# A change to a kernel

A Trainium2 kernel in raw Bass. Each change is traced through the code before it is run; then its result is given, and at the end why.

## The inputs

From the reference program:

~~~python
D_MODEL = 1024
BATCH = 1
SEQ = 256
DEPTH = 2
MEM_LEN = 256
EPS = 1e-6
RW_HEAD = 64
RW_HEADS = D_MODEL // RW_HEAD
RW_DECAY_LORA = 64
RW_AAA_LORA = 64
RW_MV_LORA = 32
RW_GN_EPS = 64e-5
GDN_HEAD = 128
GDN_HEADS = D_MODEL // GDN_HEAD
GDN_CONV = 4
GDN_CHUNK = 64
MLA_HEADS = 8
MLA_HEAD = D_MODEL // MLA_HEADS
MLA_Q_RANK = 256
MLA_KV_RANK = 256
IDX_HEADS = 8
IDX_HEAD = 64
TOPK_MAX = 256
Q_BLOCK = 128
XA_HEADS = 4
XA_HEAD = D_MODEL // XA_HEADS
D_FF = 2816
N_EXPERTS = 8
TOP_K = 2
D_FF_EXPERT = 3584
N_DENSE = (DEPTH + 1) // 2
N_MOE = DEPTH // 2
A_SPLITS = (D_MODEL, D_MODEL, D_MODEL, RW_DECAY_LORA, RW_AAA_LORA)
B_SPLITS = (3 * D_MODEL, GDN_HEADS, GDN_HEADS)
C_SPLITS = (MLA_Q_RANK, MLA_KV_RANK, IDX_HEAD, IDX_HEADS)
A_IN = sum(A_SPLITS)
B_IN = sum(B_SPLITS)
C_IN = sum(C_SPLITS)
G_IN = 3 * D_MODEL
D_IN = A_IN + B_IN + C_IN + G_IN
kernel_name = 'hybrid_rwkv7_gdn_dsa_moe_block'
~~~

The reference program's inputs, by name, type and shape:

~~~text
x: float32 [1, 256, 1024]
mem: float32 [1, 256, 1024]
norm_mix: float32 [2, 1024]
w_in: float32 [2, 1024, 9944]
rw_mu: float32 [2, 3200]
rw_w0: float32 [2, 1024]
rw_w2: float32 [2, 64, 1024]
rw_a0: float32 [2, 1024]
rw_a2: float32 [2, 64, 1024]
rw_k_k: float32 [2, 1024]
rw_k_a: float32 [2, 1024]
rw_r_k: float32 [2, 16, 64]
rw_gn_g: float32 [2, 1024]
rw_gn_b: float32 [2, 1024]
rw_v0: float32 [1, 1024]
rw_v1: float32 [1, 1024, 32]
rw_v2: float32 [1, 32, 1024]
gdn_conv: float32 [2, 4, 3072]
gdn_A_log: float32 [2, 8]
gdn_dt_bias: float32 [2, 8]
gdn_norm_g: float32 [2, 128]
mla_q_norm: float32 [2, 256]
mla_w_uq: float32 [2, 256, 1024]
mla_kv_norm: float32 [2, 256]
mla_w_uk: float32 [2, 256, 8, 128]
mla_w_uv: float32 [2, 256, 8, 128]
idx_w_q: float32 [2, 256, 512]
idx_k_g: float32 [2, 64]
idx_k_b: float32 [2, 64]
w_mix_out: float32 [2, 1024, 1024]
mem_norm: float32 [1024]
norm_xattn: float32 [2, 1024]
xa_w_q: float32 [2, 1024, 1024]
xa_w_kv: float32 [2, 1024, 2048]
xa_w_o: float32 [2, 1024, 1024]
norm_ffn: float32 [2, 1024]
ffn_w_gate: float32 [1, 1024, 2816]
ffn_w_up: float32 [1, 1024, 2816]
ffn_w_down: float32 [1, 2816, 1024]
moe_router: float32 [1, 1024, 8]
moe_w_gate: float32 [1, 8, 1024, 3584]
moe_w_up: float32 [1, 8, 1024, 3584]
moe_w_down: float32 [1, 8, 3584, 1024]
final_norm: float32 [1024]
~~~

## The kernel

This version passes the check below. Parts that the changes do not touch are left out, as marked.

~~~python
import itertools
import math
from contextlib import ExitStack
import numpy as np
import concourse.bass as bass
from concourse import mybir
F32 = mybir.dt.float32
F32R = mybir.dt.float32r
ALU = mybir.AluOpType
ACT = mybir.ActivationFunctionType
AX = mybir.AxisListType
P = 128
D = 1024
T = 256
LAYERS = 2
KT = D // P
# ... lines 17 to 20 left out
RW_PAIRS = D // P
GN_EPS = 64e-5
GH = D // P
# ... lines 24 to 27 left out
A_IN, B_IN = 3 * D + 128, 3 * D + 16
# ... lines 29 to 31 left out
SLOT = 2048
MIX_SLOTS = 4
TAPS = 260
# ... lines 35 to 77 left out
SEMS = ("in_dma par_dma mem_dma wl_dma slot0 slot1 slot2 slot3 slot4 slot5 weights_used "
        "dve_step act_step norm_ss norm_ms norm_sd rout_dma norm_xn norm_x0 norm_r norm_T feat_ready feat_half x_new "
        "x_hi x_lo mix_hi mix_lo proj_full proj_evac raw_free gate_sig rkv_ready vlow_full vlow vres_full vres_sig vres_done "
# ... lines 81 to 87 left out
        "w_hi w_lo wb_used f_hi act_f ffn_full silu act_t f_lo rt_full rt_d rt_e "
        "mo_xT mo_tok mo_m mo_A mo_yb mo_g0 mo_xg mo_used mo_act mo_tr mo_ah mo_al "
        "mo_gat mo_GA mo_gtr mo_GT mo_y mo_sc mo_x").split()
class Counter:
# ... lines 92 to 101 left out
    def need(self, name, k=1, spare=0, view=None):
        n = self.seen[name, view] = self.seen.get((name, view), 0) + k
        return self._at(name, n - spare) if n > spare else None
    def skip(self, name, k, view=None):
        self.seen[name, view] = self.seen.get((name, view), 0) + k
# ... lines 107 to 115 left out
def build(nc, x, mem, consts, params, w_in, w2, a2, v1, v2, w_uq, w_uk, w_uv, w_qI, w_mix, xa_q, xa_kv, xa_o,
          ff_g, ff_u, ff_d, router, me_g, me_u, me_d, final_norm, v_first, out):
    ctx = ExitStack()
    with ctx:
        def sb(name, shape):
            return ctx.enter_context(nc.sbuf_tensor(name, shape, F32))
        S = {n: ctx.enter_context(nc.semaphore(n)) for n in SEMS}
        bank = [ctx.enter_context(nc.psum_tensor(f"bank{i}", [P, 512], F32)) for i in range(8)]
        xt = sb("xt", [P, TT, D])
        feat = sb("feat", [P, KT, T])
        memf = sb("memf", [P, KT, T])
        cs = sb("cs", [P, NCONST])
        par = sb("par", [P, LAYERS, NPAR])
        RINGF = MIX_SLOTS * SLOT + 27 * TAPS
        ring = sb("ring", [P, RINGF])
        ring_end = nc.sbuf_base
        wl = sb("wl", [P, D])
# ... lines 133 to 139 left out
        arena = sb("arena", [P, MIXF])
        arena_end = nc.sbuf_base
        at = 0
        def rounded(name, start):
            return nc.alloc_sbuf_tensor_at(name, [P, SLOT], F32R, offset=arena_end - 4 * (MIXF - start))
# ... lines 145 to 150 stand in the diff
            v = buf[:, start:start + math.prod(shape)]
            names = "abcd"[:len(shape)]
            if len(shape) > 1:
                v = v.rearrange(f"p ({' '.join(names)}) -> p {' '.join(names)}", **dict(zip(names, shape)))
            return v
        def area(*shape):
            nonlocal at
            v = view(arena, at, *shape)
            at += math.prod(shape)
# ... lines 160 to 162 left out
        xn = view(arena, NORM_AT, TT, D)
        sqj = view(arena, NORM_AT + TT * D, D)
        rkv = area(24, T)
        qkv = view(ring, MIX_SLOTS * SLOT, 27, TAPS)
# ... lines 167 to 230 left out
        vt = area(TT, D)
# ... lines 232 to 236 left out
        at = NORM_AT + TT * D + D
        kf_x, vt_x = area(KT, T), area(TT, D)
        at = 0
        def parts(*shape):
            a = area(math.prod(shape)).bitcast(mybir.dt.bfloat16)
            return [view(a, i * math.prod(shape), *shape) for i in range(2)]
# ... lines 243 to 248 left out
        at = NORM_AT + TT * D + D
        xtok = view(area(2 * D).bitcast(BF16), 0, 2, TT, D)
# ... lines 251 to 264 left out
        def b4(ap, n=4):
            return ap.unsqueeze(1).to_broadcast([ap.shape[0], n, ap.shape[1]])
        def bk(i, lo=0, w=512):
            return bank[i][:, lo:lo + w]
        def bk4(i):
            return bank[i][:, :].rearrange("p (a b) -> p a b", a=4)
        def slot_ap(s):
            return ring[:, s * SLOT:(s + 1) * SLOT]
# ... lines 273 to 292 left out
        def woven(main, other, side, n, ahead=lambda k: True, skip=0):
            for k, _ in enumerate(main):
                if ahead(k):
                    fill(side, n)
                if k >= skip:
# ... lines 298 to 328 left out
        def col_chunk(w, c0, n=512):
            k = w.shape[0] // P
            return [(0, (k, n), rows(w)[:, :, c0:c0 + n], 0, P)]
        def half_chunk(w, c0, h):
            return [(0, (4, 512), rows(w)[:, 4 * h:4 * h + 4, c0:c0 + 512], 0, P)]
        def mix_chunks(l):
            w = w_in[l]
            for i in range(12):
                yield col_chunk(w, 256 * i, 256)
            yield [(0, (8, 128), rows(w)[:, :, 3 * D:3 * D + 128], 0, P)]
            if l:
                yield [(0, (8, 32), rows(v1[l - 1]), 0, P), (256, (1, D), v2[l - 1].unsqueeze(1), 0, 32)]
            for i in range(12):
                yield col_chunk(w, A_IN + 256 * i, 256)
            yield [(0, (8, 16), rows(w)[:, :, A_IN + 3 * D:A_IN + 3 * D + 16], 0, P)]
            for i in range(4):
                yield col_chunk(w, G0 + 256 * i, 256)
            for i in range(4):
                yield col_chunk(w, G0 + D + 256 * i, 256)
            for i in range(2):
                yield col_chunk(w, C0 + 256 * i, 256)
            kc = rows(w)[:, :, C0 + 512:C0 + 576]
            yield [(0, (8, 128), kc, 0, P), (1024, (8, 8), rows(w)[:, :, C0 + 576:C0 + 584], 0, P)]
            for i in range(4):
                yield col_chunk(xa_kv[l], 256 * i, 256)
            for w_ in (w_uq[l], w_uk[l], w_uv[l]):
                yield [(0, (2, D), rows(w_), 0, P)]
            yield [(0, (2, 512), rows(w_qI[l]), 0, P)]
# ... lines 357 to 363 stand in the diff
                yield col_chunk(xa_q[l], 256 * i, 256)
            for i in range(4):
                yield half_chunk(xa_o[l], 512 * (i // 2), i % 2)
        def ffn_chunks(g, u, d, n):
            for f in range(0, n, 256):
                w = 256
                yield col_chunk(g, f, w)
                yield col_chunk(u, f, w)
                yield [(0, (w // P, D), rows(d[f:f + w]), 0, P)]
# ... lines 373 to 377 left out
        def down_chunks(n, e):
            f = n % STEPS * FE_STEP
            for h in range(2):
                yield view_of((2, D)), rows(me_d[0, e, f + 256 * h:f + 256 * h + 256])
# ... lines 382 to 400 left out
        def view_of(shape):
            return lambda b: view(ring, b * FFN_SLOT, *shape)
        class Stream:
            def __init__(self):
                self.n, self.last, self.count = 0, {}, [0] * MIX_SLOTS
            def next(self, slots):
                s = self.pos % slots
                self.pos += 1
# ... lines 409 to 412 left out
            def phase(self):
                self.pos = 0
        sp_s, pe_s = Stream(), Stream()
# ... lines 416 to 436 left out
        def side_banks(l):
# ... lines 438 to 442 left out
            for n, units in enumerate(tiles):
                k = next(k for k, e in enumerate(ends) if starts[n] < e)
                b = 3 if free[k] and banks and banks[-1][0] == 7 and starts[n + 1] <= ends[k] else 7
                banks.append((b, last.get(b)))
# ... lines 447 to 450 left out
        def _(sp):
# ... lines 452 to 454 left out
            def load(chunk, slots, rounds=0):
# ... lines 456 to 458 left out
                landed[s] += 16 * sum(1 + (src.shape[-1] < shape[1]) for _, shape, src, _, _ in chunk)
                mix_due.append(landed[s])
                for col, shape, src, p0, np_ in chunk:
                    dst = slot_ap(s)[p0:p0 + np_, col:col + math.prod(shape)].rearrange("p (k n) -> p k n", k=shape[0])
                    sp.dma_start(dst[:, :, 0:src.shape[-1]], src).then_inc(S[f"slot{s}"], 16)
                    if src.shape[-1] < shape[1]:
                        sp.dma_start(dst[:, :, src.shape[-1]:], src).then_inc(S[f"slot{s}"], 16)
            nff = [0]
            def ring_free(l, base):
                n = nff[0]
                b = ff_slot(n)
                if n - base >= FFN_BUFS:
                    sp.wait_ge(S["w_lo"], n - FFN_BUFS + 1)
                elif b < MIX_SLOTS:
# ... lines 473 to 477 left out
                ffn_due.append(landed[b])
                return b
            for l in range(LAYERS):
                sp_s.phase()
                if l:
                    sp.wait_ge(S["w_lo"], nff[0])
                for i, ch in enumerate(mix_chunks(l)):
# ... lines 485 to 487 left out
                    if not l and i == MIX_SLOTS:
                        sp.dma_start(rout[:, :, :], rows(router)).then_inc(S["rout_dma"], 16)
                    if i == MIX_SLOTS:
# ... lines 491 to 496 left out
                    load(ch, MIX_SLOTS)
                base = nff[0]
                if l == 0:
                    for ch in ffn_chunks(ff_g[0], ff_u[0], ff_d[0], FF):
                        b = ring_free(0, base)
                        for _, shape, src, _, _ in ch:
                            sp.dma_start(view(ring, b * FFN_SLOT, *shape), src).then_inc(S[f"slot{b}"], 16)
            def load_moe(chunks):
                for dst, src in chunks:
                    b = ring_free(1, base)
                    sp.dma_start(dst(b), src).then_inc(S[f"slot{b}"], 16)
            for n in range(NE * STEPS):
                load_moe(moe_chunks(n, n // STEPS))
                if n == 0:
                    sp.wait_ge(S["x_new"], 20)
                    sp.dma_start(memf[:, 0:4, :].rearrange("p a b -> p (a b)"),
# ... lines 513 to 516 left out
            for t in range(TT):
# ... lines 518 to 520 left out
                sp.dma_start(out[t * P:(t + 1) * P, :], yflat[:, t * D:(t + 1) * D]).then_inc(S["in_dma"], 16)
            sp.wait_ge(S["in_dma"], 48)
        @block.tensor
        def _(pe):
# ... lines 525 to 528 left out
            def tr(o, i_):
                return tr_(o, i_, C("ident")[0:i_.shape[0], 0:i_.shape[0]])
            held = [False]
            def release(i):
                if owed[0] and not held[0]:
                    i.then_inc(S["weights_used"], owed[0])
                    owed[0] = 0
            def chunk(slots):
                s, _ = pe_s.next(slots)
                pe.wait_ge(S[f"slot{s}"], next(mix_seen))
                return slot_ap(s)
            def unread(n, b):
# ... lines 541 to 553 stand in the diff
                    pe.wait_ge(S["proj_evac"], due)
                return bk(7, 0, 256)
            def side_slots(l):
                first = c.seen["proj_evac", None]
                for n, (b, last) in enumerate(side_banks(l)):
                    c.need("proj_evac", 1)
                    if last is None:
                        pe.wait_ge(S["proj_evac"], first)
                    else:
                        pe.wait_ge(S["proj_evac"], first + last + 1)
                    yield bk(b, 0, 256)
            def bank_back(l, k):
                done = sum(n for n, _ in list(side_stretches(l))[:k]) // 4
                used = [n for n, (b, _) in enumerate(side_banks(l)) if b == 3 and n < done]
                pe.wait_ge(S["proj_evac"], side_first[0] + used[-1] + 1)
            def proj(w, ntiles, src, kt=KT):
                for j in range(ntiles):
                    o = proj_slot()
                    for k in range(kt):
                        m = mm(o, w[:, k, j * P:(j + 1) * P], src[:, k, :], start=k == 0, stop=k == kt - 1)
                        if k == 0:
                            release(m)
                        if k == kt - 1:
                            m.then_inc(S["proj_full"], 1)
            def proj_chunks(n, src):
                for _ in range(n):
                    w = chunk(MIX_SLOTS).rearrange("p (k n) -> p k n", k=KT)
                    proj(w, 2, src)
                    owed[0] += 1
            def proj_parts(highs, rows_due=True):
                for high in highs:
                    s = pe_s.pos % MIX_SLOTS
                    chunk(MIX_SLOTS)
                    if rows_due:
                        pe.wait_ge(S["x_hi"], c.need("x_hi", 2))
                    pe.wait_ge(S["mix_lo"], c.need("mix_lo"))
                    w = [a[:, :].rearrange("p (k n) -> p k n", k=KT) for a in (high, mix_lo[s])]
                    for j in range(2):
                        o = proj_slot()
                        for i, (wi, xi) in enumerate(((0, 0), (1, 0), (0, 1))):
                            if rows_due and i == 2:
                                pe.wait_ge(S["x_lo"], c.need("x_lo", 2))
                                rows_due = False
                            for k in range(KT):
                                m = mm(o, w[wi][:, k, j * P:(j + 1) * P], (x_hi, x_lo)[xi][:, k, :], start=i == 0 and k == 0, stop=i == 2 and k == KT - 1)
                                if i == 0 and k == 0:
                                    release(m)
                        m.then_inc(S["proj_full"], 1)
                    owed[0] += 1
            def proj_tok(w, src, kt, quarters):
                for t in range(TT):
                    for q in range(quarters):
                        o = proj_slot()
                        for k in range(kt):
                            m = mm(o, src[:, k, t * P:(t + 1) * P], w[:, k, q * 256:(q + 1) * 256], start=k == 0, stop=k == kt - 1)
                            if k == 0:
                                release(m)
                            if k == kt - 1:
                                m.then_inc(S["proj_full"], 1)
            def norm(used=True, spare=0):
                unread(spare, 2)
                for t, done in enumerate(("norm_x0", "norm_xn")):
                    pe.wait_ge(S[done], c.need(done))
                    for k in range(KT):
                        m = tr(bk(4 + k // 2, (k % 2) * 256 + t * P, P), xn[:, t, k * P:(k + 1) * P])
                        if not k and not t:
                            release(m)
# ... lines 621 to 689 left out
            def dense_beside(chunks, slot, step, src=feat):
                for _ in range(chunks):
                    w = chunk(MIX_SLOTS).rearrange("p (k n) -> p k n", k=KT)
                    for j in range(2):
                        o = slot()
                        for k in range(KT):
                            m = mm(o, w[:, k, j * P:(j + 1) * P], src[:, k, :], start=k == 0, stop=k == KT - 1)
                            if k == 0:
                                release(m)
                            if k == KT - 1:
                                m.then_inc(S["proj_full"], 1)
                                owed[0] += j
                            if k % step == step - 1:
                                yield
# ... lines 704 to 721 stand in the diff
                w = chunk(MIX_SLOTS)
                o = side_slot()
                for k in range(KT):
                    m = mm(o, w[:, k * P:(k + 1) * P], feat[:, k, :], start=k == 0, stop=k == KT - 1)
                    if k == 0:
                        release(m)
                    if k == KT - 1:
                        m.then_inc(S["proj_full"], 1)
# ... lines 730 to 732 left out
                for t in range(TT):
                    for k in range(KT):
                        m = mm(o[:, 8 * t:8 * t + 8], feat[:, k, t * P:(t + 1) * P], w[:, 1024 + 8 * k:1032 + 8 * k], start=k == 0, stop=k == KT - 1)
                        if k == KT - 1 and t:
                            m.then_inc(S["proj_full"], 1)
# ... lines 738 to 740 left out
            def gdn_beside(l):
# ... lines 742 to 744 left out
                w = chunk(MIX_SLOTS)[:, 0:128].rearrange("p (k n) -> p k n", k=KT)
                slot()
                b = side_banks(l)[24][0]
                for k in range(KT):
                    for h in range(2):
                        m = mm(bk(b, h * T, T)[32 * h:32 * h + 8], w[:, k, 8 * h:8 * h + 8], feat[:, k, :], start=k == 0, stop=k == KT - 1)
                        if h == 0 and k == 0:
                            release(m)
                    if k == KT - 1:
                        m.then_inc(S["proj_full"], 1)
# ... lines 755 to 805 left out
            def rwkv(l):
# ... lines 807 to 817 left out
                w = chunk(MIX_SLOTS)
                proj(w[:, 0:1024].rearrange("p (k n) -> p k n", k=KT), 1, feat)
                owed[0] += 1
                side_first[0] = c.seen["proj_evac", None]
                if l:
                    w = chunk(MIX_SLOTS)
                    pe.wait_ge(S["rkv_ready"], c.need("rkv_ready"))
                    for k in range(KT):
                        m = mm(bk(2, 0, T)[0:32], w[:, 32 * k:32 + 32 * k], rkv[:, 16 + k, :], start=k == 0, stop=k == KT - 1)
                        if k == 0:
                            release(m)
# ... lines 829 to 873 left out
            def recur_rw(g):
                heads = [(i, h) for i in range(4) for h in range(2)]
                def part(b, i, h):
                    return bk(b, 64 * i, 64)[HALF[h]]
                def right(q):
                    for i, h in heads:
# ... lines 880 to 883 left out
                for q in range(RW_CHUNKS):
# ... lines 885 to 887 left out
                    for i, h in heads:
# ... lines 889 to 895 left out
                    if more:
                        for i, h in heads:
# ... lines 898 to 902 left out
                    for i, h in heads:
                        z, r = HALF[h], HALF[1 - h]
                        m = mm(part(5, i, h), Vad[:, i, q, z], (GA, GB)[h][:, i, q, r], start=not i, stop=True, skip_group_check=True)
                    if q:
                        for i, h in heads:
# ... lines 908 to 910 left out
                    if more:
                        pe.wait_ge(S["rc_Sn"], c.need("rc_Sn"))
                        for i, h in heads:
# ... lines 914 to 918 left out
            def front_gd(heads, bufs):
                gt, kq, dec, (b_bc, b_ss, b_kk, b_tr) = bufs
                for h in heads:
# ... lines 922 to 941 left out
            def gdn(l):
                pe.wait_ge(S["gd_g"], c.need("gd_g"))
                pe.wait_ge(S["gd_ab"], c.need("gd_ab"))
                for t in range(TT):
                    release(tr(bk(4, 16 * t, 8), g8[0:8, t * P:(t + 1) * P]))
# ... lines 947 to 958 left out
                keys = dense_beside(4, proj_slot, 4, memf)
# ... lines 960 to 1005 left out
            def attention(heads, kt, kf, vt, side=None):
                def logits(h):
                    for qt in range(TT):
                        for k in range(kt):
                            m = mm(bk(2 + h % 2, 256 * qt, 256), qf[:, h * kt + k, qt * P:(qt + 1) * P], kf[:, h * kt + k, :], start=k == 0, stop=k == kt - 1)
                            if not qt and not k:
                                release(m)
                            if qt and k == kt - 1:
                                m.then_inc(S["at_L"], 1)
                logits(0)
                logits(1)
                for h in range(heads):
                    if side is not None:
                        next(side)
                    pe.wait_ge(S["at_p"], c.need("at_p"))
                    for s in range(TT):
                        for qt in range(TT):
                            m = tr(bk(4 + h % 2, 256 * s + P * qt, P), Pr[:, h % 2, qt * 256 + s * P:qt * 256 + (s + 1) * P])
                            if s and qt:
                                m.then_inc(S["at_T"], 1)
                    if h + 2 < heads:
                        logits(h + 2)
                    if side is not None:
                        next(side)
                    pe.wait_ge(S["at_PT"], c.need("at_PT"))
                    for d in range(kt):
                        j = h * kt + d
                        due = c.need("at_Of", 1, spare=2)
                        if due is not None:
                            pe.wait_ge(S["at_Of"], due)
                        for s in range(TT):
                            m = mm(bk(6 + j % 2, 0, T), vt[:, s, j * P:(j + 1) * P], PT[:, h % 2, s * 256:(s + 1) * 256], start=s == 0, stop=s == 1)
                            if s:
                                m.then_inc(S["at_O"], 1)
                pe.wait_ge(S["at_Of"], c.need("at_Of", 0))
# ... lines 1041 to 1070 left out
            def mla(l, keys):
# ... lines 1072 to 1097 left out
                pe.wait_ge(S["proj_evac"], c.need("proj_evac", 0))
# ... lines 1099 to 1108 left out
            def to_residual(src, merging=False):
                for i in range(4):
                    h, half = i // 2, i % 2
                    s = pe_s.pos % MIX_SLOTS
                    w = chunk(MIX_SLOTS).rearrange("p (k n) -> p k n", k=4)
                    if i:
                        pe.wait_ge(S["mix_lo"], c.need("mix_lo"))
                        w_hi, w_lo = (a[:, :].rearrange("p (k n) -> p k n", k=4) for a in (late_hi[i - 1], mix_lo[s]))
                    if i in (1, 2):
                        pe.wait_ge(S["x_hi"], c.need("x_hi"))
                        pe.wait_ge(S["x_lo"], c.need("x_lo"))
# ... lines 1120 to 1134 left out
            def xattn(l):
                proj_chunks(1, feat)
                proj_parts(late_hi)
                pe.wait_ge(S["proj_evac"], c.need("proj_evac", 0))
# ... lines 1139 to 1142 left out
            def weights_of(*shape):
                b = ff_slot(nff[0])
                nff[0] += 1
                pe.wait_ge(S["w_lo"], c.need("w_lo"))
                return [view(w_parts[b][i], 0, *shape) for i in range(2)]
            def ffn(steps):
                for f in range(steps):
# ... lines 1150 to 1169 left out
                    wd = weights_of(2, D)
# ... lines 1171 to 1185 left out
                c.skip("x_new", 4)
# ... lines 1187 to 1223 left out
            def moe():
                busy = [None]
                width = [pe.shape_register(e) for e in range(2)]
                counts = [pe.value_load(widths[0:1, e:e + 1], min_val=LEAST, max_val=T) for e in range(NE)]
                def part_of(*shape):
                    b = ff_slot(nff[0])
                    nff[0] += 1
                    pe.wait_ge(S["w_lo"], nff[0])
                    return [view(w_parts[b][i], 0, *shape) for i in range(2)]
                def up(n, phase):
                    e = n // STEPS
                    w = part_of(4, FE_STEP), part_of(4, FE_STEP)
                    for p in range(2):
# ... lines 1237 to 1244 left out
                        for j in range(2):
                            o = bk(fill_ % 3, j * T, T).shape_from_register(width[e % 2])
                            col = (2 * p + j) * P
                            for i, (wi, xi) in enumerate(PASSES):
                                for k in range(KT):
                                    m = mm(o, w[k // 4][wi][:, k % 4, col:col + P], xg[:, e % 2, xi, k, :].shape_from_register(width[e % 2]),
                                           start=i == 0 and k == 0, stop=i == 2 and k == KT - 1)
                        m.then_inc(S["mo_used"], 1)
                def down(n, h):
                    e, f = n // STEPS, n % STEPS
                    w = part_of(2, D)
# ... lines 1256 to 1259 left out
                    for d in range(KT):
                        o = bk(3 + d // 2, (d % 2) * T, T).shape_from_register(width[e % 2])
                        for j in range(2):
                            for i, (wi, xi) in enumerate(PASSES):
                                m = mm(o, w[wi][:, j, d * P:(d + 1) * P],
                                       act_parts[xi][:, 2 * (pair % 4) + j, :].shape_from_register(width[e % 2]),
# ... lines 1266 to 1308 left out
                for n in range(NE * STEPS):
                    if n % STEPS == 0:
                        e = n // STEPS
                        pe.move_shape([width[e % 2]], [[(1, counts[e])]])
# ... lines 1313 to 1332 left out
            for l in range(LAYERS):
                norm(True, 8 if l else 0)
                pe_s.phase()
# ... lines 1336 to 1341 left out
                pe_s.phase()
# ... lines 1343 to 1381 left out
        def _(act):
            c = Counter(S)
            sc = nc.scalar
            def norm(src, gain, l, dst, x_new=(0, 0)):
                norm_scale(src, dst is None, x_new)
                if dst is not None:
                    norm_gain(gain, l, dst)
# ... lines 1389 to 1404 left out
            def norm_last(src):
                for t in range(TT):
# ... lines 1407 to 1413 left out
                    y_ = yflat[:, t * D:(t + 1) * D if t == 0 else t * D + D // 2]
                    sc.activation(y_, y_, ACT.Copy, scale=small[:, 6 + t:7 + t]).then_inc(*c.inc("norm_x0"))
            def norm_gain(gain, l, dst):
                for k in range(KT // 2):
# ... lines 1418 to 1420 left out
                    sc.activation(dst[:, k, :], bk(4 + k // 2, (k % 2) * 256, T), ACT.Copy, scale=pc(l, gain, k)).then_inc(*c.inc("feat_ready"))
                c.skip("norm_T", 2)
            nproj = [0]
            def side_evac(dst, src, **kw):
                act.wait_ge(S["proj_full"], c.need("proj_full"))
                act.wait_ge(*c.last())
                sc.activation(dst, src, ACT.Copy, **kw).then_inc(*c.inc("proj_evac"))
            def evac(dst, f=ACT.Copy, **kw):
                n = nproj[0] % 2
# ... lines 1430 to 1436 stand in the diff
                sc.activation(x_hi[:, 4 * h:4 * h + 4, :], src[:, 4 * h:4 * h + 4, :], ACT.Copy).then_inc(*c.inc("x_hi"))
            def normed_high():
                rows_high(feat, 0)
                act.wait_ge(S["feat_half"], c.need("feat_half", 4))
                rows_high(feat, 1)
            def mix_high(l, n, high=None):
                n += len(list(mix_chunks(l))) if n < 0 else 0
                act.wait_ge(S[f"slot{n % MIX_SLOTS}"], mix_due[l * len(list(mix_chunks(0))) + n])
                act.wait_ge(*c.last())
                sc.activation((mix_hi[n % 3] if high is None else high)[:, :], slot_ap(n % MIX_SLOTS), ACT.Copy).then_inc(*c.inc("mix_hi"))
            def residual_high(l, first, src):
                mix_high(l, first + 1, late_hi[0])
                if src is yacc:
                    act.wait_ge(S["merged"], c.need("merged", 8))
                rows_high(src, 1)
                mix_high(l, first + 2, late_hi[1])
                rows_high(src, 0)
                mix_high(l, first + 3, late_hi[2])
            def inverted(sets, corners=False):
# ... lines 1456 to 1476 left out
                yield 1
                if corners:
                    for i in range(len(sets)):
                        act.wait_ge(S["inv_V"], c.need("inv_V"))
                        act.wait_ge(*c.last())
# ... lines 1482 to 1492 stand in the diff
                    for _ in range(units - 1):
                        yield
                    side_evac(dst[:, j, :], bk(banks[j], 0, T))
                    yield
            def gdn_beside(l):
# ... lines 1498 to 1505 left out
                act.wait_ge(S["proj_full"], c.need("proj_full"))
                for h in range(2):
                    sc.activation(qkv[0:8, 25 + h, 3:3 + T], bk(banks[24], h * T, T)[32 * h:32 * h + 8], ACT.Copy).then_inc(*c.inc("proj_evac" if h else "act_step"))
                yield
                yield from side_gates(gate_rw, 4, banks[25:])
            def gates(dst):
                for i in range(2):
                    act.wait_ge(*c.last())
                    sc.activation(dst[:, 4 * i:4 * i + 4, :], dst[:, 4 * i:4 * i + 4, :], ACT.Sigmoid).then_inc(*c.inc("gate_sig"))
            def front_rw(l, cp):
# ... lines 1516 to 1521 left out
                def turned(dst):
                    act.wait_ge(S["rw_tr"], c.need("rw_tr"))
                    act.wait_ge(*c.last())
                    sc.activation(dst, bk4(6), ACT.Copy).then_inc(*c.inc("rw_tm"))
# ... lines 1526 to 1576 left out
            def rwkv(l):
                for n in range(25):
# ... lines 1579 to 1581 left out
                    evac(raw[:, n % 4, 3:259])
                    if n % 2 and n // 2 + 3 < A_CHUNKS:
                        mix_high(l, n // 2 + 3)
                    if not l and n == 3:
                        norm_gain("mem_norm", 0, memf)
                        c.skip("feat_half", 4)
# ... lines 1588 to 1627 left out
                c.skip("raw_free", 24)
# ... lines 1629 to 1663 left out
            def front_gd(l, heads, bufs):
                gt, kq, dec, (b_bc, b_ss, b_kk, b_tr) = bufs
                for h in heads:
# ... lines 1667 to 1729 left out
            def keys_beside():
                for n in range(KT):
                    yield
                    evac(kf_x[:, n, :])
# ... lines 1734 to 1745 left out
            def attention(heads, kt, masked, side=None):
                def weights(h):
                    act.wait_ge(S["at_max"], c.need("at_max"))
                    for qt in range(TT):
                        src = Lm[:, h % 2, qt * T:(qt + 1) * T] if masked else bk(2 + h % 2, qt * T, T)
                        act.wait_ge(*c.last())
                        sc.activation(Pr[:, h % 2, qt * T:(qt + 1) * T], src, ACT.Exp, bias=amax[:, h % 2, qt:qt + 1], accum_out=asum[:, h % 2, qt:qt + 1]).then_inc(*c.inc("at_exp"))
                weights(0)
                weights(1)
                for h in range(heads):
                    if side is not None:
                        next(side)
                    act.wait_ge(S["at_T"], c.need("at_T"))
                    act.wait_ge(*c.last())
                    sc.activation(PT[:, h % 2, :], bk(4 + h % 2), ACT.Copy).then_inc(*c.inc("at_PT"))
                    for d in range(kt):
                        j = h * kt + d
                        act.wait_ge(S["at_O"], c.need("at_O"))
                        act.wait_ge(*c.last())
                        sc.activation(branch[:, j, :], bk(6 + j % 2, 0, T), ACT.Copy).then_inc(*c.inc("at_Of"))
                    if side is not None:
                        next(side)
                    if h + 2 < heads:
                        weights(h + 2)
# ... lines 1770 to 1788 left out
            def mla(l, keys):
# ... lines 1790 to 1798 left out
                for n in range(8):
                    evac(qf[:, n, :], scale=P ** -0.5)
                for n in range(8):
                    evac(kf[:, n, :])
                for n in range(8):
                    evac(vt[:, n // 4, (n % 4) * 256:(n % 4 + 1) * 256])
                for n in range(4):
                    evac(qI[:, n, :])
                for n in range(16):
                    h = n % 8
                    act.wait_ge(S["ix_full"], c.need("ix_full"))
                    due = c.need("ix_free", 1, spare=4)
                    if due is not None:
                        act.wait_ge(S["ix_free"], due)
                    act.wait_ge(*c.last())
# ... lines 1814 to 1822 stand in the diff
                    if n % 2 == 0 and n < 6:
                        mix_high(l, n // 2 - 7, late_hi[n // 2])
                    evac(qf[:, n, :], scale=256 ** -0.5)
                cross()
            nf = [0]
            nff = [0]
            def high_part():
# ... lines 1830 to 1836 left out
                sc.activation(w_parts[b][0], ring[:, b * FFN_SLOT:(b + 1) * FFN_SLOT], ACT.Copy).then_inc(*c.inc("w_hi"))
# ... lines 1838 to 1848 left out
            def moe():
                made = [2]
                def hi():
# ... lines 1852 to 1857 left out
                    sc.activation(w_parts[b][0], ring[:, b * FFN_SLOT:(b + 1) * FFN_SLOT], ACT.Copy).then_inc(S["w_hi"], 1)
# ... lines 1859 to 1937 left out
            for l in range(LAYERS):
# ... lines 1939 to 1942 left out
                mix_high(l, 1)
# ... lines 1944 to 1946 left out
                mix_high(l, 2)
# ... lines 1948 to 1968 left out
        def _(dve):
# ... lines 1970 to 1973 left out
            def norm(src, gain=None, l=0, dst=None):
                norm_scale(src)
                norm_gain(gain, l, dst)
            def weighed(src, t):
                if t == 0:
                    dve.wait_ge(S["par_dma"], 48)
                v.tensor_tensor(yflat[:, t * D:(t + 1) * D], src[:, t, :], memf[:, 0:4, :].rearrange("p a b -> p (a b)"),
                                ALU.mult).then_inc(*c.inc("dve_step"))
                dve.wait_ge(*c.last())
            def scale_last(t):
                dve.wait_ge(S["norm_ss"], c.need("norm_ss"))
                v.tensor_scalar(small[:, 2 + t:3 + t], small[:, t:t + 1], 1.0 / D, EPS, ALU.mult, ALU.add).then_inc(*c.inc("norm_ms"))
# ... lines 1986 to 1989 left out
            def norm_scale(src):
                dve.wait_ge(S["norm_ss"], c.need("norm_ss", 2))
                v.tensor_scalar(small[:, 2:4], small[:, 0:2], 1.0 / D, EPS, ALU.mult, ALU.add).then_inc(*c.inc("norm_ms"))
# ... lines 1993 to 1998 left out
            def norm_gain(gain, l, dst):
                c.skip("norm_T", 2)
                for k in range(KT // 2, KT):
                    if k % 2 == 0:
                        dve.wait_ge(S["norm_T"], c.need("norm_T"))
                    v.tensor_scalar(dst[:, k, :], bk(4 + k // 2, (k % 2) * 256, T), pc(l, gain, k), None, ALU.mult).then_inc(*c.inc("feat_half"))
                    dve.wait_ge(*c.last())
            def rows_low(src, h):
                dve.wait_ge(S["x_hi"], c.need("x_hi"))
                k = slice(4 * h, 4 * h + 4)
                v.tensor_tensor(x_lo[:, k, :], src[:, k, :], x_hi[:, k, :].bitcast(F32), ALU.subtract).then_inc(*c.inc("x_lo"))
                dve.wait_ge(*c.last())
            def mix_low(s, high):
                dve.wait_ge(S["mix_hi"], c.need("mix_hi"))
                v.tensor_tensor(mix_lo[s][:, :], slot_ap(s), high[:, :].bitcast(F32), ALU.subtract).then_inc(*c.inc("mix_lo"))
                dve.wait_ge(*c.last())
            def late_slot(l, n):
                return (len(list(mix_chunks(l))) + n) % MIX_SLOTS
            def residual_low(l, first, src):
                mix_low(late_slot(l, first + 1), late_hi[0])
                rows_low(src, 1)
                mix_low(late_slot(l, first + 2), late_hi[1])
                rows_low(src, 0)
# ... lines 2022 to 2024 left out
            def convs(l):
                for n in range(24):
                    dst = qkv[:, n, 0:T]
                    dve.wait_ge(S["proj_evac"], c.need("proj_evac"))
                    v.tensor_scalar(dst, qkv[:, n + 1, 0:T], pc(l, "conv", n), None, ALU.mult).then_inc(*c.inc("dve_step"))
                    dve.wait_ge(*c.last())
                    for i in range(1, 4):
                        if i == 2:
                            yield
                        v.scalar_tensor_tensor(dst, qkv[:, n + 1, i:i + T], pc(l, "conv", 24 * i + n), dst,
# ... lines 2035 to 2037 left out
            def gated(g, first):
                c.skip("proj_evac", KT)
# ... lines 2040 to 2047 left out
            def inverted(sets, corners=False):
                q4 = lambda ap: ap.rearrange("p (a b) -> p a b", a=4)
                c.skip("inv_V", len(sets) if corners else 0)
# ... lines 2051 to 2064 left out
                c.skip("inv_V", len(sets) * (2 if corners else 1))
# ... lines 2066 to 2140 left out
            def rwkv(l):
                pad_raw()
                for n in range(25):
                    dst = rkv[:, n, :] if n < 24 else lora
                    dve.wait_ge(S["proj_evac"], c.need("proj_evac"))
                    v.tensor_tensor(dst, raw[:, n % 4, 2:258], raw[:, n % 4, 3:259], ALU.subtract).then_inc(*c.inc("dve_step"))
                    dve.wait_ge(*c.last())
                    v.scalar_tensor_tensor(dst, dst, pc(l, "mu", n), raw[:, n % 4, 3:259], ALU.mult, ALU.add).then_inc(*c.inc("raw_free"))
                    dve.wait_ge(*c.last())
                    if n % 2 and n // 2 + 3 < A_CHUNKS:
                        mix_low((n // 2 + 3) % MIX_SLOTS, mix_hi[n // 2 % 3])
                    if not l and n == 3:
                        norm_gain("mem_norm", 0, memf)
# ... lines 2154 to 2171 left out
                for g in range(2):
# ... lines 2173 to 2180 left out
                    woven(inverted([rw_set(i, i) for i in range(2)]), b, conv, 0, skip=2)
# ... lines 2182 to 2184 left out
                c.skip("proj_evac", 1)
# ... lines 2186 to 2240 left out
            def front_gd(l, heads, bufs):
                t2 = lambda ap: ap.rearrange("p (a b) -> p a b", a=2)
                gt, kq, dec, (b_bc, b_ss, b_kk, b_tr) = bufs
                for h in heads:
# ... lines 2245 to 2301 left out
            def recur_gd(g):
                for t in range(TT):
# ... lines 2304 to 2316 left out
                    dve.wait_ge(S["gr_V"], c.need("gr_V"))
                    v.tensor_copy(gV, bk4(1)).then_inc(*c.inc("gr_Vs"))
                    dve.wait_ge(*c.last())
                    yield
                    if t == 0:
                        dve.wait_ge(S["gr_S"], c.need("gr_S"))
# ... lines 2323 to 2329 stand in the diff
                    if masked:
                        v.tensor_tensor(Lm[:, h % 2, :], bk(2 + h % 2), neg, ALU.add).then_inc(*c.inc("dve_step"))
                        dve.wait_ge(*c.last())
                        src = Lm[:, h % 2, :]
                    else:
                        src = bk(2 + h % 2)
                    v.tensor_reduce(amax[:, h % 2, :], src.rearrange("p (a b) -> p a b", a=2), AX.X, ALU.max,
                                      negate=True).then_inc(*c.inc("at_max"))
                    dve.wait_ge(*c.last())
                largest(0)
                largest(1)
                for h in range(heads):
                    dve.wait_ge(S["at_exp"], c.need("at_exp", 2))
                    v.reciprocal(ainv[:, h % 2, :], asum[:, h % 2, :]).then_inc(*c.inc("dve_step"))
                    dve.wait_ge(*c.last())
                    for qt in range(TT):
                        s = slice(qt * T, qt * T + T)
                        v.tensor_scalar(Pr[:, h % 2, s], Pr[:, h % 2, s], ainv[:, h % 2, qt:qt + 1], None, ALU.mult).then_inc(*c.inc("at_p" if qt else "dve_step"))
                        dve.wait_ge(*c.last())
                    if h:
# ... lines 2350 to 2355 stand in the diff
                    dve.wait_ge(S["at_L"], c.need("at_L"))
                    v.tensor_reduce(amax[:, h % 2, :], bk((2, 3, 0, 1)[h]).rearrange("p (a b) -> p a b", a=2), AX.X, ALU.max,
                                      negate=True).then_inc(*c.inc("at_max"))
                    dve.wait_ge(*c.last())
                def scaled(h):
# ... lines 2361 to 2372 left out
            def mla(l):
                dve.wait_ge(S["proj_evac"], c.need("proj_evac", 6))
# ... lines 2375 to 2402 left out
                c.skip("proj_evac", 44)
# ... lines 2404 to 2417 left out
                        v.max(m8, score[:, qt, :]).then_inc(*c.inc("dve_step"))
                        dve.wait_ge(*c.last())
                        v.match_replace(score[:, qt, :], m8, score[:, qt, :], TAKEN).then_inc(*c.inc("dve_step"))
                        dve.wait_ge(*c.last())
                v.tensor_scalar(negm, score, (FILL + TAKEN) / 2, -1.0, ALU.is_le, ALU.add).then_inc(*c.inc("dve_step"))
# ... lines 2423 to 2428 stand in the diff
                def merge(h):
                    dve.wait_ge(S["at_Of"], c.need("at_Of"))
                    v.tensor_tensor(gate_ml[:, h, :], gate_ml[:, h, :], branch[:, h, :], ALU.mult).then_inc(*c.inc("dve_step"))
# ... lines 2432 to 2438 stand in the diff
                        mix_low(late_slot(l, first + 3), late_hi[2])
                        for _ in range(2 if first == -4 else 0):
                            low_part()
                    for t in range(TT):
                        dve.wait_ge(S["mix_full"], c.need("mix_full"))
# ... lines 2444 to 2448 left out
            def low_part():
                b = ff_slot(nff[0])
                nff[0] += 1
                dve.wait_ge(S["w_hi"], c.need("w_hi"))
                v.tensor_tensor(w_parts[b][1], ring[:, b * FFN_SLOT:(b + 1) * FFN_SLOT], w_parts[b][0], ALU.subtract
                                ).then_inc(*c.inc("w_lo"))
# ... lines 2455 to 2536 left out
            def moe():
                def lo():
                    b = ff_slot(nff[0])
                    nff[0] += 1
                    dve.wait_ge(S["w_hi"], nff[0])
                    v.tensor_tensor(w_parts[b][1], ring[:, b * FFN_SLOT:(b + 1) * FFN_SLOT], w_parts[b][0], ALU.subtract
                                    ).then_inc(S["w_lo"], 1)
# ... lines 2544 to 2604 left out
                y_ = yflat[:, D + D // 2:2 * D]
# ... lines 2606 to 2608 left out
            for l in range(LAYERS):
                norm(xt, "norm_mix", l, feat)
                for h in range(2):
                    rows_low(feat, h)
                mix_low(1, mix_hi[1])
# ... lines 2614 to 2616 left out
                mix_low(2, mix_hi[2])
# ... lines 2618 to 2623 left out
                for h in range(2):
                    rows_low(feat, h)
                for n in range(3):
                    mix_low(late_slot(l, n - 7), late_hi[n])
                c.skip("proj_evac", 8)
# ... lines 2629 to 2644 left out
def pack_params(i):
    out = np.zeros((LAYERS, P, NPAR), np.float32)
    for l in range(LAYERS):
# ... lines 2648 to 2654 left out
        for name, a in vec.items():
            a = np.asarray(a).reshape(-1, P)
            out[l, :, PCOL[name]:PCOL[name] + a.shape[0]] = a.T
# ... lines 2658 to 2663 left out
def kernel(**inputs):
# ... lines 2665 to 2667 left out
    arrays = {"x": inp["x"].reshape(T, D), "mem": inp["mem"].reshape(T, D), "consts": make_consts(),
              "params": pack_params(inp)}
    for n in _WEIGHTS:
        a = inp[n]
        if n in ("mla_w_uk", "mla_w_uv"):
            a = a.reshape(LAYERS, 256, D)
        if n == "moe_router":
            a = a.reshape(D, NE)
# ... lines 2676 to 2678 left out
    args = [nc.dram_tensor(n, a.shape, F32, kind="ExternalInput").ap() for n, a in arrays.items()]
    v_first = nc.dram_tensor("v_first", (P, KT * T), F32, kind="Internal").ap()
    out = nc.dram_tensor("out", (T, D), F32, kind="ExternalOutput").ap()
    build(nc, *args, v_first, out)
    r = run_bass_kernel_spmd(nc, [arrays], core_ids=[0])
    return r.results[0]["out"].reshape(1, T, D)
~~~

## The check

Each version is built for the chip and then run in the instruction-level simulator with its race detector on. The run must end, and the outputs must be finite and agree with the reference within bounds. A version can fail by a data race, a semaphore race, a deadlock, NaN or inf, wrong values, a read of memory that it has not written, or a refusal by the build. The simulator fills memory that was never written with NaN and refuses most reads of bytes that still belong to an earlier tile. The race detector takes semaphore waits and drains, with what follows from them, as order. Queue order serves between TensorE's matmuls and transposes, except in the row-tile case below; on another engine it does not order a compute instruction's write after an earlier compute instruction's read, whatever the distance. It also counts as data races, when nothing orders them, two engines on one PSUM bank and 32-partition quadrant, reads included; two matmuls from different row tiles of one tiling mode into one bank and quadrant; and two Pool instructions in which different Q7 cores both read or both write the same 16 partitions, the cores being counted from each operand's start partition. A wait on an engine's compute instruction covers its earlier compute instructions. Most reads of SBUF or PSUM bytes last written under another tensor's name are refused, padding included.

## Change 1, to the kernel above

~~~diff
--- before.py
+++ after.py
@@ -145,6 +145,8 @@
         x_hi, x_lo = (rounded(n, start).rearrange("p (a b) -> p a b", a=KT) for n, start in (("x_hi", 23552), ("x_lo", 26560)))
         mix_hi = [rounded(f"mix_hi{i}", start) for i, start in enumerate((19456, 21504, 12800))]
         late_hi = [nc.alloc_sbuf_tensor_at("late_hi0", [P, SLOT], F32R, offset=ring_end - 4 * (RINGF - 6 * SLOT))]
+        value_hi = [nc.alloc_sbuf_tensor_at(f"value_hi{i}", [P, SLOT], F32R, offset=ring_end - 4 * (RINGF - (4 + i) * SLOT)) for i in range(2)]
+        value_hi += [late_hi[0], value_hi[0]]
         late_hi += [rounded(f"late_hi{i + 1}", start) for i, start in enumerate((17208, 14128))]
         mix_lo = [nc.alloc_sbuf_tensor_at(f"mix_lo{i}", [P, SLOT], F32R, offset=ring_end - 4 * (RINGF - i * SLOT)) for i in range(MIX_SLOTS)]
         def view(buf, start, *shape):
@@ -357,7 +359,7 @@
             for i in range(4):
                 yield col_chunk(w, G0 + 2 * D + 256 * i, 256)
             for i in range(4):
-                yield col_chunk(xa_kv[l], D + 256 * i, 256)
+                yield half_chunk(xa_kv[l], D + 512 * (i // 2), i % 2)
             for i in range(4):
                 yield half_chunk(w_mix[l], 512 * (i // 2), i % 2)
             for i in range(4):
@@ -541,13 +543,13 @@
                 for _ in range(n):
                     mm(bk(b), C("ident"), C("cumask"), start=True, stop=True)
             nproj, side_first = [0], [0]
-            def proj_slot():
+            def proj_slot(width=T):
                 n = nproj[0] % 2
                 nproj[0] += 1
                 due = c.need("proj_evac", 1, spare=2)
                 if due is not None:
                     pe.wait_ge(S["proj_evac"], due)
-                return bk(n, 0, 256)
+                return bk(n, 0, width)
             def side_slot():
                 due = c.need("proj_evac", 1, spare=1)
                 if due is not None:
@@ -704,18 +706,29 @@
             def gates_beside(slot, step):
                 yield from dense_beside(4, slot, step)
             def values_beside():
-                for _ in range(4):
-                    w = chunk(MIX_SLOTS).rearrange("p (k n) -> p k n", k=KT)
+                pe.wait_ge(S["x_hi"], c.need("x_hi", 2))
+                pe.wait_ge(S["x_lo"], c.need("x_lo", 2))
+                for i in range(4):
+                    half, s = i % 2, pe_s.pos % MIX_SLOTS
+                    chunk(MIX_SLOTS)
+                    pe.wait_ge(S["mix_lo"], c.need("mix_lo"))
+                    w_hi, w_lo = (a[:, :].rearrange("p (k n) -> p k n", k=4) for a in (value_hi[i], mix_lo[s]))
+                    if not half:
+                        outs = []
                     for t in range(TT):
-                        o = proj_slot()
-                        for k in range(KT):
-                            m = mm(o, memf[:, k, t * P:(t + 1) * P], w[:, k, :], start=k == 0, stop=k == KT - 1)
-                            if k == 0:
-                                release(m)
-                            if k == KT - 1:
-                                m.then_inc(S["proj_full"], 1)
+                        if not half:
+                            outs.append(proj_slot(2 * T))
+                        for k in range(4):
+                            for p, (a, b) in enumerate(((x_hi, w_hi), (x_hi, w_lo), (x_lo, w_hi))):
+                                m = mm(outs[t], a[:, 4 * half + k, t * P:(t + 1) * P], b[:, k, :],
+                                       start=not half and k == 0 and p == 0, stop=half == 1 and k == 3 and p == 2)
+                                if k == 0 and p == 0:
+                                    release(m)
+                            if k == 3:
+                                if half:
+                                    m.then_inc(S["proj_full"], 1)
                                 owed[0] += t
-                            if k % 4 == 3:
+                            if k % 2:
                                 yield
             def gate_and_latent_beside():
                 yield from dense_beside(6, side_slot, 2)
@@ -1430,7 +1443,7 @@
                 nproj[0] += 1
                 act.wait_ge(S["proj_full"], c.need("proj_full"))
                 act.wait_ge(*c.last())
-                sc.activation(dst, bk(n, 0, 256) if dst.shape[-1] != 8 else
+                sc.activation(dst, bk(n, 0, dst.shape[-1]) if dst.shape[-1] != 8 else
                   bk(n, 0, 16).rearrange("p (a b) -> p a b", a=2), f, **kw).then_inc(*c.inc("proj_evac"))
             def rows_high(src, h):
                 act.wait_ge(*c.last())
@@ -1482,11 +1495,13 @@
                         sc.activation(gB[0:64, i, 1], bk(4 + i, 0, T)[0:64].rearrange("p (a b) -> p a b", a=4), ACT.Copy).then_inc(*c.inc("inv_VU"))
                     yield 0
                     yield 1
-            def values_beside():
+            def values_beside(l):
                 for n in range(8):
-                    i, t = n // 2, n % 2
-                    yield
-                    evac(vt_x[:, t, i * 256:(i + 1) * 256])
+                    yield
+                    if n in (0, 3):
+                        mix_high(l, -14 + n // 3, value_hi[2 + n // 3])
+                    if n % 4 > 1:
+                        evac(vt_x[:, n % 2, n // 4 * 512:(n // 4 + 1) * 512])
                     yield
             def side_gates(dst, units, banks=(7,) * KT):
                 for j in range(KT):
@@ -1814,9 +1829,13 @@
                     sc.activation(rl[n % 4], bk(2 + h % 4, 0, 256), ACT.Relu).then_inc(*c.inc("ix_rl"))
                 for n in range(8):
                     evac(gate_ml[:, n, :])
+                    if n in (0, 1):
+                        rows_high(memf, n)
+                    if n in (3, 5):
+                        mix_high(l, -16 + n // 4, value_hi[n // 4])
                 gates(gate_ml)
                 sc.preload_act_table_set("natural_log_exp_and_others")
-                attention(8, 1, True, values_beside())
+                attention(8, 1, True, values_beside(l))
             def xattn(l):
                 normed_high()
                 for n in range(8):
@@ -2323,7 +2342,7 @@
                         v.tensor_copy(gS, bk4(0)).then_inc(*c.inc("gr_Ss"))
                         dve.wait_ge(*c.last())
                     yield
-            def attention(heads, masked, merge):
+            def attention(l, heads, masked, merge):
                 neg = negm.rearrange("p a b -> p (a b)")
                 def largest(h):
                     dve.wait_ge(S["at_L"], c.need("at_L"))
@@ -2350,6 +2369,8 @@
                         merge(h - 1)
                     if h + 2 < heads:
                         largest(h + 2)
+                    if h in (0, 3):
+                        mix_low(late_slot(l, -14 + h // 3), value_hi[2 + h // 3])
                 merge(heads - 1)
             def cross():
                 def largest(h):
@@ -2423,6 +2444,10 @@
                 dve.wait_ge(*c.last())
                 v.scalar_tensor_tensor(negm, negm, 1e30, C("fill").rearrange("p (a b) -> p a b", a=2), ALU.mult, ALU.add).then_inc(*c.inc("dve_step"))
                 dve.wait_ge(*c.last())
+                for h in range(2):
+                    rows_low(memf, h)
+                for n in range(2):
+                    mix_low(late_slot(l, -16 + n), value_hi[n])
                 c.skip("at_Of", 8 * l)
                 c.skip("proj_evac", KT)
                 dve.wait_ge(S["gate_sig"], c.need("gate_sig", 2))
@@ -2432,7 +2457,7 @@
                     dve.wait_ge(*c.last())
                     v.tensor_tensor(yacc[:, h, :], yacc[:, h, :], gate_ml[:, h, :], ALU.add).then_inc(*c.inc("merged"))
                     dve.wait_ge(*c.last())
-                attention(8, True, merge)
+                attention(l, 8, True, merge)
             def residual(l, first):
                 for h in range(2):
                     if h:
~~~

### Trace

**Step 1. The hunks.**
- Allocation: `value_hi` adds F32R tensors over ring floats 8192..10240 and 10240..12288. Entry 2 is `late_hi[0]` (12288..14336) and entry 3 is `value_hi[0]`.
- `mix_chunks`: the four value chunks become (4, 512) half chunks.
- `proj_slot(width)`: up to 512 columns of banks 0 and 1.
- `values_beside` on PE: split products from `x_hi`, `x_lo`, `value_hi`, `mix_lo`; 4 outputs instead of 8.
- `evac`: the source width follows `dst`.
- `values_beside(l)` on ACT: 2 `mix_high`, 4 `evac` instead of 8.
- ACT `mla`: `rows_high(memf, ..)` and two `mix_high` in the gate loop.
- DVE: `attention(l, ...)` with two `mix_low`; `mla` gains `rows_low` twice and `mix_low` twice.

**Step 2. Do chunk indices and shapes fit?** From the end of `mix_chunks`: `xa_o` is -4..-1, `xa_q` -8..-5, `w_mix` -12..-9, values -16..-13. ACT in the gate loop has n=3 giving -16 with `value_hi[0]`, and n=5 giving -15 with `value_hi[1]`. Beside attention, n=0 gives -14 and n=3 gives -13. DVE uses -16, -15, then -14 at h=0 and -13 at h=3, with matching buffers. A half chunk is 4 x 512 = 2048 floats, a full slot. PE views it with `k=4` and pairs it with `a[:, 4 * half + k, ...]`, so contraction tiles 0..3 then 4..7 are right.

**Step 3. Does the PSUM accumulation survive two open groups?** At i=0, t=0 and t=1 take two different banks from `proj_slot(2 * T)`. Each has `start` once, at half 0, k 0, p 0, and `stop` at half 1, k 3, p 2. Each output is 512 fp32, one bank. The attention uses banks 2 to 7. `start` therefore clears no foreign group. The second pair, at i=2, waits with spare 2 for the evacuations of the first pair. ACT's `nproj` also advances by 4, so bank parity agrees.

**Step 4. Do the generators stay in step?** PE yields at k=1 and k=3: 2 per t, 4 per chunk, 16 in all. ACT yields twice for each of 8 values of n, also 16. Eight heads call `next` twice each. PE finishes i=1, t=0 in call 6, and ACT's n=2 evacuation is in call 6, after `at_Of` of head 2; PE's call 6 stands before its wait for `at_PT`, so it needs nothing from that ACT call. The last evacuation, n=7, is in call 16, where PE's i=3, t=1 also ends. Chunk -14 is needed in call 9 (head 4) and DVE makes it at h=0; chunk -13 is needed in call 13 and comes at h=3. No cycle here.

**Step 5. Is `value_hi[0]` overwritten while still being read?** ACT rewrites it at n=3, after the n=2 evacuation that waited for `proj_full` from i=1, t=0. That wait covers PE's earlier reads of chunk -16. DVE's read precedes the `mix_lo` that PE awaited. Likewise `late_hi[0]` is reused for the residual only after the n=7 evacuation, which covers every value matmul.

**Step 6. Can the FFN loads land in ring slots 4 and 5 too soon?** SP issues them after `load` of chunk -1, whose slot needs chunk -5 used. Chunk -5 is in `xattn`, past the values. Closed on that order.

**Step 7. Are `x_hi` and `x_lo` free during `mla`?** They cover arena floats 23552..25600 and 26560..28608. ACT writes `x_hi` while DVE may be selecting from `score`. The placements of `score`, `Lm`, `qf` and the rest are left out, so an overlap can be neither shown nor excluded. `qkv` is a convolution buffer of the earlier stage; other tenants of that range are not printed.

**Step 8. Do the counters for the new parts agree?** `x_hi`: 2 more increments, DVE needs 1 twice, PE needs 2. `x_lo`: 2 more, PE needs 2. `mix_hi` and `mix_lo`: 4 more each, 4 more needs each. These agree.

**Step 9. Does `proj_evac` still agree on every engine?** ACT's increments for the values fall from 8 to 4. PE calls `proj_slot` 4 times instead of 8, so PE's count follows. DVE keeps its own `seen` and passes over evacuations it does not use through constants: in `mla`, `need("proj_evac", 6)`, `c.skip("proj_evac", 44)`, then `c.skip("proj_evac", KT)`, and `c.skip("proj_evac", 8)` around `xattn`. The 44 and KT are to cover `qf` 8, `kf` 8, `vt` 8, `qI` 4, the gate 8, old values 8, and with KT the 8 keys: 28 + 8 + 8 + 8 = 52 = 44 + 8. The diff alters none of these skips. DVE's count is therefore 4 too high after layer 0.

**Step 10. What does the surplus do?** In layer 0, DVE after `mla` only skips `proj_evac`; `cross` waits on `at_L`. In layer 1, let E be the true count before `rwkv`. DVE at n=0 runs `dve.wait_ge(S["proj_evac"], c.need("proj_evac"))` with E + 4 + 1 = E + 5. That is the fifth evacuation, n=4, into `raw[:, 0, 3:259]`. The buffer has four entries, `n % 4`, and n=4 overwrites what DVE has yet to read at n=0. DVE's `raw_free` increment exists for this reuse. ACT's wait lies in left-out lines 1579 to 1581, but a reuse guard is needed for the base to be race-free. ACT gets E + 4, then waits for the first `raw_free`; DVE waits for E + 5 before producing it. Neither moves, and PE and SP stall behind them.

**Step 11. Remaining checks.** `evac` with `dst.shape[-1]` gives 256 for `raw`, `qf` and `gate_ml`, and 512 for `vt_x`. The F32R operands of the value matmuls are all F32R in SBUF, with fp32 output in PSUM.

**Step 12. Weighing.** The new products, banks and reuse order hold. The surplus of 4 in DVE's `proj_evac` count is certain from the printed constants and closes a cycle with the four `raw` buffers at the start of layer 1. An arena overlap with `x_hi` or `x_lo` in layer 0 would be met earlier, but only left-out lines could show it. The forecast is a hang in layer 1, with DVE waiting on `proj_evac` and ACT on `raw_free`.

Verdict before the run: it deadlocks (chance of passing: 6 in 100).

### Result

The version deadlocked.

~~~text
DeadlockException: Deadlock detected!
simulate(): machine quiescent with 7 timeline(s) still parked — deadlock:
  Core 0: ACT waits for DVE, DVE waits for ACT.
  Core 0: ACT is stuck at I-31078 (EventSemaphore, just before kernel.py:1446): raw_free (Sem130) is 49 and must be >= 50. DVE I-36808 (TensorScalarPtr, kernel.py:2167) would add 1, but comes 1 instruction after I-36806, where DVE is stuck; 48 more instructions would add to it.
  Core 0: DVE is stuck at I-36806 (TensorTensor, kernel.py:2165): proj_evac (Sem129) is 132 and must be >= 133. ACT I-31079 (Activation, kernel.py:1446) would add 1, but comes 1 instruction after I-31078, where ACT is stuck; 123 more instructions would add to it.
  Core 0: PE is stuck at I-7005 (EventSemaphore, just before kernel.py:600): mix_lo (Sem127) is 26 and must be >= 27. DVE I-36816 (TensorTensor, kernel.py:2032) would add 1, but comes 6 instructions after I-36806, where DVE is stuck; 21 more instructions would add to it.
  Core 0: PL is stuck at I-29017 (EventSemaphore, just before kernel.py:1372): rw_dec (Sem148) is 4 and must be >= 5. ACT I-31258 (Activation, kernel.py:1565) would add 1, but comes 103 instructions after I-31078, where ACT is stuck; 3 more instructions would add to it.
  Core 0: SP is stuck at I-286 (DMACopy, kernel.py:465): weights_used (Sem110) is 67 and must be >= 68. PE I-7006 (Matmult, kernel.py:600) would add 1, but comes 1 instruction after I-7005, where PE is stuck; 62 more instructions would add to it.
~~~

## Trying a fix

Steps 9 and 10 found it. Four fewer value evacuations leave DVE waiting for `proj_evac` 133 while ACT's count is 132 and ACT waits for `raw_free` 50. DVE must skip four fewer; the printed `KT` skip in `mla` permits that without touching left-out lines.

~~~diff
--- before.py
+++ after.py
@@ -2450,5 +2450,5 @@
                     mix_low(late_slot(l, -16 + n), value_hi[n])
                 c.skip("at_Of", 8 * l)
-                c.skip("proj_evac", KT)
+                c.skip("proj_evac", KT - 4)
                 dve.wait_ge(S["gate_sig"], c.need("gate_sig", 2))
                 def merge(h):
~~~

At the start of layer 1 DVE should ask for 129, which ACT reaches before it needs `raw_free` 50. The correction applies once per layer, as the four missing evacuations do. The remaining risk is a fault that the hang hid: a left-out user of the new buffers' bytes in layer 1, or a race or value error reported only later. A pass is likelier than not. Chance of passing: 80 in 100.

The patched version passed the check.

The run confirms that 4 fewer skipped evacuations per layer end the hang and that no hidden fault fails the check; the patched version was not run on a chip. The patch cures the fault and gives up no overlap and no part of the change. The printed `c.skip("proj_evac", 44)` in the same function is another place to take off 4, if left-out lines 2404 to 2417 hold no `proj_evac` wait.

## Why change 1 failed

The rule comes from the code: `need` returns an absolute count, so what an engine has needed and skipped before its next wait on a semaphore must add up to the increments really made up to that point of the program. The kernel before the change was protected by its 8 value evacuations, which DVE's constants in `mla` matched. A chip would be harmed: the two waits need each other, and the Trainium skill's page on debugging hangs lists an unsatisfiable set of semaphore waits as a cause.

The trace in hindsight. The forecast of the trace was right, and steps 9 and 10 decided it. Step 10 inferred ACT's wait from left-out lines; the message confirms it. Step 9's sharing of 44 + 8 among the stages also leaned on left-out lines. The message supports the sum: 132 made, 1 that `I-31079`, the instruction after ACT's stuck one, would add and 123 more make 256, or 128 per layer. DVE's first wait of layer 1 should therefore ask for 129, and it asks for 133, which is 4 too many.

Step 7 left open whether `x_hi` and `x_lo` overlap live arena buffers, and step 6 leaned on `load`, whose wait for a free slot is in left-out lines. The patched version keeps both and passes, which settles them for the simulator only. Step 7's aside on `qkv` does not bear on `x_hi` or `x_lo`: `qkv` is a view of `ring` from float 8192, in the range that `value_hi` and `late_hi[0]` use.

To carry over. When a change alters how often one engine increments a counted semaphore, add up that engine's increments per layer and compare them with every other engine's needs and constant skips, then follow any difference to the next real wait: a surplus can make that wait hang, and a shortfall can let it pass too early.
